# A change to a kernel

A Trainium2 kernel in Tile for eight cores. Each change is traced through the code before it is run; then its result is given, and at the end why.

## The inputs

From the reference program:

~~~python
D_MODEL = 1024
BATCH = 1
SEQ = 256
DEPTH = 1
CHUNK = 64
Q_BLOCK = 128
RWKV_WIDTH = D_MODEL // 2
RWKV_HEAD = 64
RWKV_HEADS = RWKV_WIDTH // RWKV_HEAD
DECAY_LORA = 64
AAA_LORA = 64
GATE_LORA = 128
DIFF_WIDTH = D_MODEL - RWKV_WIDTH
DIFF_HEAD = 64
DIFF_HEADS = DIFF_WIDTH // (2 * DIFF_HEAD)
MEM_LEN = 256
XATTN_HEADS = 4
XATTN_HEAD = D_MODEL // XATTN_HEADS
N_EXPERTS = 32
TOP_K = 4
D_FF = D_MODEL
SWIGLU_LIMIT = 7.0
SWIGLU_ALPHA = 1.702
MOE_BLOCK = 256
NORM_EPS = 1e-5
GN_EPS = 64e-5
RWKV_COL_SIZES = (RWKV_WIDTH, RWKV_WIDTH, RWKV_WIDTH, DECAY_LORA, AAA_LORA, GATE_LORA)
SHIFT_COLS = sum(RWKV_COL_SIZES)
IN_COLS = SHIFT_COLS + 3 * DIFF_WIDTH
kernel_name = "hybrid_rwkv7_diffattn_moe_block"
~~~

The reference program's inputs, by name, type and shape, before any split over the cores:

~~~text
x: bfloat16 [1, 256, 1024]
mem: bfloat16 [1, 256, 1024]
norm1_g: bfloat16 [1, 1024]
w_in: bfloat16 [1, 1024, 3328]
mu_shift: bfloat16 [1, 1792]
w0: bfloat16 [1, 512]
w2: bfloat16 [1, 64, 512]
a0: bfloat16 [1, 512]
a2: bfloat16 [1, 64, 512]
g2: bfloat16 [1, 128, 512]
k_k: bfloat16 [1, 512]
k_a: bfloat16 [1, 512]
r_k: bfloat16 [1, 8, 64]
lnx_g: bfloat16 [1, 512]
lnx_b: bfloat16 [1, 512]
lam_q1: bfloat16 [1, 64]
lam_k1: bfloat16 [1, 64]
lam_q2: bfloat16 [1, 64]
lam_k2: bfloat16 [1, 64]
subln_g: bfloat16 [1, 128]
w_out: bfloat16 [1, 1024, 1024]
norm2_g: bfloat16 [1, 1024]
mem_norm_g: bfloat16 [1, 1024]
wq_x: bfloat16 [1, 1024, 1024]
wkv_x: bfloat16 [1, 1024, 2048]
wo_x: bfloat16 [1, 1024, 1024]
norm3_g: bfloat16 [1, 1024]
router_w: bfloat16 [1, 1024, 32]
router_b: bfloat16 [1, 32]
moe_w1: bfloat16 [1, 32, 1024, 2048]
moe_b1: bfloat16 [1, 32, 2048]
moe_w2: bfloat16 [1, 32, 1024, 1024]
moe_b2: bfloat16 [1, 32, 1024]
final_g: bfloat16 [1024]
~~~

## The kernel

This version passes the check below. Parts that the changes do not touch are left out, as marked.

~~~python
import math
import ml_dtypes
import numpy as np
import concourse.bass as bass
from concourse import mybir
F32 = mybir.dt.float32
BF = mybir.dt.bfloat16
F16 = mybir.dt.float16
FR = mybir.dt.float32r
ACT = mybir.ActivationFunctionType
ALU = mybir.AluOpType
AX = mybir.AxisListType
G8 = [list(range(8))]
# ... lines 14 to 35 left out
def const_table():
    cols, off = [], {}
# ... lines 38 to 41 left out
        off[name] = (sum(c.shape[1] for c in cols), a.shape[1])
# ... lines 43 to 45 left out
    same = lambda n: (r // n) == (c // n)
# ... lines 47 to 71 left out
    add("jrep", (np.arange(4)[:, None] == (c // 32)).astype(np.float32))
    add("iota", np.tile(np.where(np.arange(64) < CAP, np.arange(64) + 1, -1000)[None, :], (128, 1)))
    add("own", (r // 16) == np.arange(8)[None, :])
    e4 = np.zeros((4, 4, 64))
    for e in range(4):
        e4[e, e] = 1
    add("e4", e4.reshape(4, 256))
    return np.concatenate(cols, 1), off
def kernel(tc, ins, outs):
    nc = tc.nc
    out = outs[0]
    V, S, P, T = nc.vector, nc.scalar, nc.gpsimd, nc.tensor
# ... lines 84 to 93 left out
    with (
        tc.tile_pool(name="keep", bufs=1) as kp,
        tc.tile_pool(name="w", bufs=4) as wp,
        tc.tile_pool(name="psA", bufs=5, space=bass.MemoryType.PSUM) as psA,
        tc.tile_pool(name="psB", bufs=3, space=bass.MemoryType.PSUM) as psB,
    ):
        def pa(shape=(128, 512), dt=F32, name="pa"):
            return psA.tile(list(shape), dt, name=name, tag="pa")
        def pb(shape=(128, 512), dt=F32, name="pb"):
            return psB.tile(list(shape), dt, name=name, tag="pb")
        kp0 = kp
        cstB = kp.tile([128, ctab.shape[1] - nsp], BF, name="cstB")
        def C(name, p0=0, p1=128):
            o, w = coff[name]
            return cstA[p0:p1, o : o + w] if o < nsp else cstB[p0:p1, o - nsp : o - nsp + w]
        pool_p1 = tc.tile_pool(name="p1", bufs=1)
        p1 = pool_p1.__enter__()
        cstA = p1.tile([128, nsp], BF, name="cstA")
        lda, ldp = nc.scalar.dma_start, nc.gpsimd.dma_start
        chain = []
        def gate(d, src):
            tc.add_manual_dep(
                d.ins, src.ins.name,
                mybir.DependencyInfo(mybir.DependencyClass.Sync, mybir.DependencyReason.DATA), reason="issue order",
            )
        def ld(depth=4, /, **kw):
            d = nc.sync.dma_start(**kw)
            if len(chain) >= depth:
                gate(d, chain[-depth])
            chain.append(d)
# ... lines 124 to 130 left out
        xt = kp.tile([128, 2, 1024], BF, name="xt")
        x = ins["x"]
        itab = kp.tile([128, 256], F16, name="itab_s")
        i16 = itab[:, 0:128]
        g1b = p1.tile([128, 1024], BF, name="g1b", tag="gain")
# ... lines 136 to 140 left out
        wA = p1.tile([128, 8, 832], BF, name="wA")
        pid2 = pid_sp // 2
        def ldw(dst, n, src, depth=4):
            ld(depth, out=wA[:, :, dst : dst + n], in_=win[:, :, bass.ds(src, n)])
# ... lines 145 to 149 left out
        lora = p1.tile([128, 2, 64], BF, name="lora")
        colb = kp.tile([128, 12], BF, name="colb")
        colc = kp.tile([128, 2], BF, name="colc")
# ... lines 153 to 164 left out
        for i, n in enumerate(("w2", "a2")):
# ... lines 166 to 170 left out
        g2w = p1.tile([128, 64], BF, name="g2w")
        ldp(out=colc[:, 0:1], in_=col(mu[1664:1792]))
        ldp(out=g2w[:], in_=ins["g2"][0])
        lamt = p1.tile([128, 4, 64], BF, name="lamt")
        for i, n in enumerate(["lam_q1", "lam_k1", "lam_q2", "lam_k2"]):
# ... lines 176 to 178 left out
        pool_pm = tc.tile_pool(name="pm", bufs=1, side="right")
        pm = pool_pm.__enter__()
        memt = pm.tile([128, 2, 1024], BF, name="memt")
        ld(out=memt[:], in_=ins["mem"][0].rearrange("(b p) f -> p b f", p=128))
        gmb = pm.tile([128, 1024], BF, name="gmb")
        ld(out=gmb[:], in_=ins["mem_norm_g"][0:1, :].partition_broadcast(128)[:, 0, :])
        wkv = ins["wkv_x"][0].rearrange("(k p) f -> p k f", p=128)
        wk = pm.tile([128, 8, 256], BF, name="wk")
        wv = pm.tile([128, 8, 256], BF, name="wv")
        ld(out=wk[:], in_=wkv[:, :, bass.ds(pid2 * 256, 256)])
        ld(out=wv[:], in_=wkv[:, :, bass.ds(pid2 * 256 + 1024, 256)])
        wout = p1.tile([128, 1024], BF, name="wout")
        ld(out=wout[0:64, :], in_=ins["w_out"][0, bass.ds(pid_sp * 64, 64), :])
        ld(out=wout[64:128, :], in_=ins["w_out"][0, bass.ds(pid_sp * 64 + 512, 64), :])
        wo = pm.tile([128, 2, 512], BF, name="wo")
        ld(out=wo[:], in_=ins["wo_x"][0].rearrange("(k p) f -> p k f", p=128))
        wq = kp.tile([128, 8, 256], BF, name="wq")
        ld(out=wq[:], in_=ins["wq_x"][0].rearrange("(k p) f -> p k f", p=128))
        g4 = pm.tile([4, 3, 256], BF, name="g4")
        for i, v in enumerate([ins["norm2_g"][0], ins["norm3_g"][0], ins["final_g"][:]]):
            lds(out=g4[:, i, :], in_=v.rearrange("(j f) -> j f", j=4))
        rw = kp.tile([128, 8, 32], BF, name="rw")
        lds(out=rw[:], in_=ins["router_w"][0].rearrange("(k p) f -> p k f", p=128))
        rbb = kp.tile([128, 32], BF, name="rbb")
        lds(out=rbb[:], in_=ins["router_b"][0:1, :].partition_broadcast(128)[:, 0, :])
        b1t = kp.tile([4, 2048], BF, name="b1t")
        lds(out=b1t[:], in_=ins["moe_b1"][0])
        b2t = kp.tile([4, 1024], BF, name="b2t")
        lds(out=b2t[:], in_=ins["moe_b2"][0])
        wunits = {}
        w1d, w2d = ins["moe_w1"][0], ins["moe_w2"][0]
        def load_unit(pool, key, tag, after=()):
            e, kind = key
            t = pool.tile([128, 8, 1024], BF, name=f"wu{e}{kind}", tag=tag)
            if kind == "g":
                src = w1d[e, :, 0:1024]
            elif kind == "l":
                src = w1d[e, :, 1024:2048]
            else:
                src = w2d[e]
            src = src.rearrange("(k p) f -> p k f", p=128)
            for q in range(8):
                if kind == "w":
# ... lines 222 to 224 left out
                d = ld(4, out=t[:, ks, cs], in_=src[:, ks, cs])
                if q < len(after) and after[q] is not None:
                    gate(d, after[q])
            wunits[key] = t
        order = []
        for kinds in (("g", "l"), ("w",)):
            for pr in range(2):
                order += [(e, kd_) for kd_ in kinds for e in (2 * pr, 2 * pr + 1)]
        for key in order[:4]:
            load_unit(wp, key, "wu")
        rsn = [0]
        def rsqrt(out, xin, n, eps=None, floor=None):
            rsn[0] += 1
            nm = f"rq{rsn[0]}"
            ta = kp.tile([128, n], F32, name=nm + "a")
            tb = kp.tile([128, n], F32, name=nm + "b")
            tp = kp.tile([128, n], F32, name=nm + "p")
            tx = kp.tile([128, n], F32, name=nm + "x")
            a, b, p, xx = ta[:], tb[:], tp[:], tx[:]
            if eps is not None:
# ... lines 245 to 249 left out
            )
            if n == 1:
                V.scalar_tensor_tensor(b, a, xx, a, op0=ALU.mult, op1=ALU.mult)
                V.tensor_scalar(p, b, 0.375, -1.25, op0=ALU.mult, op1=ALU.add)
                V.tensor_scalar(p, p, b, 1.875, op0=ALU.mult, op1=ALU.add)
                V.tensor_tensor(out, p, a, op=ALU.mult)
            else:
                V.tensor_tensor(b, a, a, op=ALU.mult)
                V.tensor_tensor(b, b, xx, op=ALU.mult)
                V.tensor_scalar(p, b, 0.375, -1.25, op0=ALU.mult, op1=ALU.add)
                V.tensor_tensor(p, p, b, op=ALU.mult)
# ... lines 261 to 267 stand in the diff
            xgs = []
            for b in range(2):
                xg = p1.tile([128, 1024], F16, name=nm + f"xg{b}", tag=f"xg{b}")
                mul.tensor_tensor(xg[:], src[:, b, :], gain[:], op=ALU.mult)
                xgs.append(xg)
            for b in range(2):
                xg = xgs[b]
                sq = p1.tile([128, 1024], BF, name=nm + "sq", tag="nsq")
# ... lines 276 to 282 stand in the diff
                S.copy(dst[:, 4:8, o : o + 128], ptv[:, 4:8, :])
            rsqrt(rs[:], ss[:], 2, eps=1e-5)
            for b in range(2):
                V.tensor_scalar(dg[:, b, :], i16, rs[:, b : b + 1], None, op0=ALU.mult)
            def bcast():
                ps = pb((128, 256), name=nm + "rb")
                T.matmul(ps[:], lhsT=onef[:], rhs=dg[:].rearrange("p a t -> p (a t)"), start=True, stop=True)
                return ps
            return rs, bcast
        xT1 = p1.tile([128, 8, 257], F16, name="xT1")
        V.memset(xT1[:, :, 0:1], 0.0)
        xrs, xrb = stats_T(xt, g1b, xT1, 1, "x", V, p1)
        def proj2m(c0s, name):
            ps = pa((128, len(c0s), 129), name=name)
            for i, c0 in enumerate(c0s):
                for k in range(8):
                    for h in range(2):
                        T.matmul(
                            ps[64 * h : 64 * h + 64, i, :], lhsT=wA[:, k, c0 : c0 + 64],
                            rhs=xT1[:, k, 128 * h : 128 * h + 129],
                            start=(k == 0), stop=(k == 7), tile_position=(0, 64 * h), skip_group_check=True,
# ... lines 304 to 312 left out
        def shift(t, i, m, name):
            a = p1.tile([128, 128], F32, name=name + "a", tag="sha", bufs=2)
            o = p1.tile([128, 128], F16, name=name)
            S.activation(a[:], t[:, i, 1:129], ACT.Copy, scale=omu[:, m : m + 1])
# ... lines 317 to 322 left out
        pdup = pb((128, 12), name="pdup")
# ... lines 324 to 331 left out
        S.copy(rsH[64:128, :], xrb[64:128, 127:256])
# ... lines 333 to 341 left out
        P.tensor_copy(blk[:], C("blk"))
        k_ = shift(proj2e(pk, "pk"), 0, 1, "k")
        S.copy(rsF[:, 1:257], xrb[:])
        sqk = p1.tile([128, 128], FR, name="sqk")
        S.activation(sqk[:], k_[:], ACT.Square, scale=cf[:, 7:8])
# ... lines 347 to 350 left out
        S.activation(thw[:], wd_[:], ACT.Tanh)
        plw = pa((128, 2, 128), name="plw")
        for i, src in enumerate((thw, ad_)):
            for h in range(2):
                hs = slice(64 * h, 64 * h + 64)
                plw_i = T.matmul(
                    plw[hs, i, :], lhsT=lora[hs, i, :], rhs=src[hs, :], start=True, stop=True,
                    tile_position=(64 * h, 64 * h), skip_group_check=True,
                )
        pss = pa((128, 2), name="pss")
# ... lines 361 to 364 left out
        for h in range(2):
            V.tensor_scalar(dgk[:, h, :], i16, inv[:, h : h + 1], None, op0=ALU.mult)
        pinv = pa((128, 128), name="pinv")
        for h in range(2):
            T.matmul(
                pinv[64 * h : 64 * h + 64, :], lhsT=onef[:, 0:64], rhs=dgk[:, h, :], start=True, stop=True,
                tile_position=(0, 64 * h), skip_group_check=True,
# ... lines 372 to 376 left out
        S.activation(sg[:, 0, :], plw[:, 0, :], ACT.Tanh, bias=half[:, 0:1], scale=0.5)
        S.activation(sg[:, 1, :], plw[:, 1, :], ACT.Tanh, bias=half[:, 1:2], scale=0.5)
# ... lines 379 to 381 left out
        V.tensor_tensor_scan(sc[:, 0, :], C("reset"), sig, 0.0, op0=ALU.mult, op1=ALU.add)
# ... lines 383 to 385 left out
        S.activation(en[:], sc[:, 0, :], ACT.Exp, scale=KAP)
        S.activation(ep[:], sc[:], ACT.Exp, scale=-KAP)
# ... lines 388 to 402 left out
        P.tensor_copy(F4[:, 0, :], KR[:, 0, :])
        e64 = ep[:, 0, :].rearrange("p (h t) -> p h t", h=2)[:, :, 63:64].to_broadcast([128, 2, 64])
        hv = lambda ap: ap.rearrange("p (h t) -> p h t", h=2)
        P.tensor_tensor(hv(F4[:, 2, :]), hv(Kh[:]), e64, op=ALU.mult)
        P.tensor_tensor(hv(F4[:, 1, :]), hv(Bh[:]), e64, op=ALU.mult)
        gm = p1.tile([128, 2, 4, 128], F16, name="gm")
        N_ = p1.tile([128, 2, 2, 128], F16, name="N1", tag="NN", bufs=2)
# ... lines 410 to 412 left out
        gmask = C("gmask").rearrange("p (o f) -> p o f", o=1)
        for j in range(2):
            js = slice(64 * j, 64 * j + 64)
            Al = pa((128, 128), name="Al")
            T.matmul(Al[:], lhsT=KR[js, 0, :], rhs=Bh[js, :], start=True, stop=True)
            V.tensor_tensor(N_[:, 1, j, :], Al[:], C("n16l"), op=ALU.mult)
            pg = pa((128, 512), name="pg")
# ... lines 420 to 422 left out
            V.tensor_tensor(N_[:, 0, j, :], pg[:, 0:128], C("n16u"), op=ALU.mult)
            Als.append(Al)
            pgs_.append(pg)
            gram_inst = mmi
        man.__exit__(None, None, None)
        Tc = p1.tile([128, 2, 2, 128], F16, name="T1", tag="TT", bufs=2)
        fl3 = lambda t: t[:].rearrange("p a b t -> p (a b) t")
        V.tensor_tensor(fl3(Tc), fl3(N_), bc3(i16, 4), op=ALU.add)
        for j in range(2):
            Al, pg = Als[j], pgs_[j]
            V.tensor_tensor(B1[:, j, :], Al[:], C("b1l"), op=ALU.mult)
            V.tensor_tensor(B2[:, j, :], Al[:], C("b2l"), op=ALU.mult)
# ... lines 435 to 440 left out
        ptk = pa((128, 4, 128), F16, name="ptk")
        for q, src in enumerate((F4[:, 0, :], F4[:, 1, :], F4[:, 2, :], v_[:])):
            T.transpose(ptk[:, q, :], src, i16)
        tk = p1.tile([128, 4, 2, 64], F16, name="tk")
        S.copy(tk[:].rearrange("p q j t -> p q (j t)"), ptk[:])
        tz = p1.tile([128, 2, 2, 64], F16, name="tz")
        V.memset(tz[:], 0.0)
        P.tensor_copy(tz[64:128, 0, :, :], tk[64:128, 1:3, 0, :])
        P.tensor_copy(tz[0:64, 1, :, :], tk[0:64, 1:3, 1, :])
        RH = p1.tile([128, 2, 2, 64], F16, name="RH")
        V.tensor_copy(RH[:, :, 0, :], ptk[:, 0, :].rearrange("p (j t) -> p j t", j=2))
        pav = pa((128, 2, 64), name="pav")
        for j in range(2):
            T.matmul(pav[:, j, :], lhsT=gm[:, j, 2, :], rhs=tk[:, 3, j, :], start=True, stop=True)
        S.copy(RH[:, :, 1, :], pav[:])
        def l2(t, a):
            return t[:, a].rearrange("p b t -> p (b t)")
        for lev in range(3):
            pu, pl = pa((128, 2, 128), name="pnu"), pa((128, 2, 128), name="pnl")
# ... lines 460 to 463 left out
            Nn = p1.tile([128, 2, 2, 128], F16, name=f"N{2 << lev}", tag="NN", bufs=2)
            V.tensor_copy(Nn[:, 0], pu[:])
            S.copy(Nn[:, 1], pl[:])
            N_ = Nn
            pu, pl = pa((128, 2, 128), name="ptu"), pa((128, 2, 128), name="ptl")
            T.matmul(pl[:].rearrange("p b t -> p (b t)"), lhsT=i16, rhs=l2(Tc, 1), start=True, stop=False, skip_group_check=True)
            for j in range(2):
                T.matmul(pl[:, j, :], lhsT=N_[:, 0, j, :], rhs=Tc[:, 1, j, :], start=False, stop=True, skip_group_check=True)
            for j in range(2):
                T.matmul(pu[:, j, :], lhsT=N_[:, 1, j, :], rhs=Tc[:, 0, j, :], start=True, stop=True)
            Tn = p1.tile([128, 2, 2, 128], F16, name=f"T{2 << lev}", tag="TT", bufs=2)
# ... lines 475 to 505 left out
        for j in range(2):
            T.matmul(
                pq[64 * j : 64 * j + 64, :], lhsT=nWG[:, j, 0, :], rhs=gm[:, j, 1, :], start=True, stop=True,
                tile_position=(0, 64 * j), skip_group_check=True,
# ... lines 510 to 512 left out
        for c in (1, 2):
            j = c // 2
            T.matmul(
                pct[64 * j : 64 * j + 64, :], lhsT=nWG[:, j, 0, :], rhs=tz[:, c - 1, 0, :], start=True, stop=True,
                tile_position=(0, 64 * j), skip_group_check=True,
# ... lines 518 to 520 left out
        for c in range(3):
            j, jn = c // 2, (c + 1) // 2
            o = slice(64 * jn, 64 * jn + 64)
            ph = pa((128, 64), name="ph")
# ... lines 525 to 528 left out
            kw = dict(tile_position=(0, 64 * jn), skip_group_check=True)
            T.matmul(ph[o, :], lhsT=tk_, rhs=tk[rs_, 3, j, :], start=True, stop=False, **kw)
            T.matmul(ph[o, :], lhsT=tb_, rhs=nWG[rs_, j, 1, :], start=False, stop=(c == 0), **kw)
            if c > 0:
# ... lines 533 to 537 left out
                T.matmul(
                    ph[o, :], lhsT=ctt[js, :], rhs=H[c], start=False, stop=True,
                    tile_position=(64 * j, 64 * jn), skip_group_check=True,
# ... lines 541 to 548 left out
        pbon = pa((128, 2), name="pbon")
# ... lines 550 to 553 left out
        for j in range(2):
            P.tensor_scalar(bvt[:, j, :], tk[:, 3, j, :], bon[:, j : j + 1], None, op0=ALU.mult)
        pgd = pb((128, 257), name="pgd")
        for k in range(8):
            pgi = T.matmul(pgd[:], lhsT=wA[:, k, 320:448], rhs=xT1[:, k, :], start=(k == 0), stop=(k == 7))
            if k == 0:
                gate(pgi, plw_i)
# ... lines 561 to 564 left out
        def proj(c0, m, name):
            ps = pb((128, 256), name=name)
# ... lines 567 to 569 left out
        ps = proj(448, 128, "pdq")
        for c in range(2):
            S.copy(qz[64 * c : 64 * c + 64, c, :], ps[64 * c : 64 * c + 64, :])
        ps = proj(576, 128, "pdk")
# ... lines 574 to 577 left out
        gate(V.tensor_copy(gdm[:, 0:1], colc[:, 0:1]), plw_i)
        gate(V.tensor_scalar(gdm[:, 1:2], colc[:, 0:1], -1.0, 1.0, op0=ALU.mult, op1=ALU.add), plw_i)
        sln = kp.tile([128, 1], F32, name="sln")
        gate(V.tensor_scalar(sln[64:128, :], colc[64:128, 1:2], 0.8, None, op0=ALU.mult), gram_inst)
        gda = p1.tile([128, 256], F32, name="gda")
        P.tensor_scalar(gda[:], gdt[:, 1:257], gdm[:, 1:2], None, op0=ALU.mult)
        V.scalar_tensor_tensor(gda[:], gdt[:, 0:256], gdm[:, 0:1], gda[:], op0=ALU.mult, op1=ALU.add)
        sgd = p1.tile([128, 256], F16, name="sgd")
        S.activation(sgd[:], gda[:], ACT.Tanh, scale=0.5)
        P.tensor_scalar(sgd[:], sgd[:], 0.5, 0.5, op0=ALU.mult, op1=ALU.add)
        pgg = pb((128, 256), name="pgg")
        T.matmul(pgg[0:64, :], lhsT=g2w[:], rhs=sgd[:], start=True, stop=True)
        gg = p1.tile([64, 256], F32, name="gg")
        S.copy(gg[:], pgg[0:64, :])
# ... lines 592 to 594 left out
        for j in range(2):
            py = pa((128, 64), name=f"py{j}")
            T.matmul(py[:], lhsT=gm[:, j, 3, :], rhs=tk[:, 3, j, :], start=True, stop=False, skip_group_check=True)
            for h in range(2):
# ... lines 599 to 601 left out
                T.matmul(
                    py[64 * h : 64 * h + 64, :], lhsT=QT[64 * j : 64 * j + 64, 64 * h : 64 * h + 64], rhs=H[c],
                    start=False, stop=False, skip_group_check=True, tile_position=(64 * j, 64 * h),
                )
            T.matmul(py[:], lhsT=gm[:, j, 1, :], rhs=nWG[:, j, 1, :], start=False, stop=True, skip_group_check=True)
            pys.append(py)
# ... lines 608 to 612 left out
        pyT = pa((64, 2, 256), F16, name="pyT")
        for j in range(2):
            yn = p1.tile([128, 64], F16, name=f"yn{j}")
            V.tensor_scalar(yn[:], pys[j][:], mv[:, j, 0:1], rsy[:, j : j + 1], op0=ALU.subtract, op1=ALU.mult)
            T.transpose(pyT[:, 1, 128 * j : 128 * j + 128], bvt[:, j, :], i16)
            T.transpose(pyT[:, 0, 128 * j : 128 * j + 128], yn[:], i16)
        o1 = p1.tile([64, 256], F32, name="o1")
        S.activation(o1[:], pyT[:, 0, :], ACT.Identity, scale=cf[0:64, 10:11], bias=cf[0:64, 11:12])
# ... lines 621 to 623 left out
        pvd = pb((128, 2, 128), name="pvd")
# ... lines 625 to 630 left out
        for b in range(2):
            S.activation(vd[:, b, :], pvd[:, b, :], ACT.Copy, scale=xrs[:, b : b + 1])
        lp = p1.tile([128, 2, 64], F32, name="lp")
        lv = lamt[:].rearrange("p (a b) f -> p a b f", b=2)
        gate(V.tensor_tensor(lp[:], lv[:, :, 0, :], lv[:, :, 1, :], op=ALU.mult), gram_inst)
# ... lines 636 to 641 left out
        um = C("umask")
# ... lines 643 to 649 left out
        for i in range(2):
            nk = 128 * (i + 1)
            psc = pb((128, 2, 256), name="psc")
            for c in range(2):
                if i == 1:
                    T.matmul(
                        psc[:, c, 0:128], lhsT=qz[:, c, 128:256], rhs=kd[:, 0:128],
                        start=True, stop=True, skip_group_check=True,
                    )
                T.matmul(
                    psc[:, c, nk - 128 : nk], lhsT=qz[:, c, 128 * i : 128 * i + 128], rhs=kd[:, nk - 128 : nk],
                    start=True, stop=False, skip_group_check=True,
                )
                T.matmul(
                    psc[:, c, nk - 128 : nk], lhsT=um[0:1, 0:128], rhs=um[0:1, 128:256],
                    start=False, stop=True, skip_group_check=True,
                )
            pscs.append(psc)
        for i in range(2):
# ... lines 669 to 675 left out
            for c in range(2):
                S.activation(
                    pe[:, c, 0:nk], psc[:, c, 0:nk], ACT.Exp, bias=mx[:, c : c + 1], scale=dsc[:, 0, i : i + 1],
# ... lines 679 to 687 left out
            pat = pb((128, 256), F16, name="pat")
            for kt in range(i + 1):
                T.transpose(pat[:, 128 * kt : 128 * kt + 128], at[:, 128 * kt : 128 * kt + 128], i16)
            aT = p1.tile([128, 256], F16, name=f"aT{i}")
            S.copy(aT[:, 0:nk], pat[:, 0:nk])
            po = pb((128, 128), name="po")
            for kt in range(i + 1):
                T.matmul(
                    po[:], lhsT=aT[:, 128 * kt : 128 * kt + 128], rhs=vd[:, kt, :], start=(kt == 0), stop=(kt == i)
                )
            od = p1.tile([128, 128], F32, name=f"od{i}")
            V.tensor_copy(od[:], po[:])
            osq = p1.tile([128, 128], F16, name=f"osq{i}")
            S.activation(osq[:], po[:], ACT.Square, scale=128.0**-0.5, accum_out=oss[:, i : i + 1])
            ods.append(od)
        rsqrt(ors[:], oss[:], 2, eps=1e-5)
        pot = pb((128, 256), F16, name="pot")
        for i in range(2):
            on = p1.tile([128, 64], F16, name=f"on{i}")
# ... lines 707 to 721 stand in the diff
        sx = kp.tile([128, 2, 32], BF, name="sx")
        for b in range(2):
            V.tensor_scalar(sx[:, b, :], C(f"sum{b}"), own[:], None, op0=ALU.mult)
        s1 = kp.tile([128, 2, 1024], F16, name="s1")
# ... lines 726 to 736 stand in the diff
        lg = kp.tile([128, 33], F32, name="lg")
        P.memset(lg[:], 0.0)
        lgr = kp.tile([128, 8, 33], F32, name="lgr")
        pool_w2 = tc.tile_pool(name="w2p", bufs=3, reuse_waits="tile")
        wp2 = pool_w2.__enter__()
        pool_p2 = tc.tile_pool(name="p2", bufs=1, reuse_waits="tile")
        kp = pool_p2.__enter__()
        r1 = kp.tile([128, 2, 1024], F16, name="r1")
        def alltoall(dst, src):
            fl = lambda t: (t if isinstance(t, bass.AP) else t[:]).rearrange("p b f -> p (b f)")
            with tc.collective(replica_groups=G8, shared_outs=[fl(dst)], sems=1) as cc:
                (recv,) = cc.sems
                inc = cc.remote_dma_broadcast_einops(
                    fl(dst), fl(src), remote_sem=recv, rearrange="R (S p) f -> S (R p) f"
                )
                cc.wait_inc(recv, inc, acquire=[fl(dst)])
                return cc.last_trigger
        tr1 = alltoall(r1, s1)
        load_unit(wp2, order[4], "wu2")
        p2 = kp
        def row_rs(hsrc, nm):
            sq = p2.tile([128, 256], BF, name=nm + "sq")
            ssf = p2.tile([128, 1], F32, name=nm + "ss")
            S.activation(sq[:], hsrc[:], ACT.Square, accum_out=ssf[:])
            return rs_from(ssf, nm)
        def rs_from(ssf, nm):
            rs = p2.tile([128, 1], F32, name=nm + "rs")
            ps = pa((128, 1), name=nm + "ps")
# ... lines 765 to 767 left out
        bjf = kp0.tile([128, 128], F32, name="bjf")
        P.tensor_copy(bjf[:], C("bj"))
        def sum4(recv, pieces, extra=None):
            ps = pa((128, 256), name="psum4")
            for j in range(4):
                o = ps[32 * j : 32 * j + 32, :]
                mm = [(lh, rh) for lh, rh in pieces(j)]
                for n, (lh, rh) in enumerate(mm):
                    T.matmul(o, lhsT=lh, rhs=rh, start=(n == 0), stop=(n == len(mm) - 1), tile_position=(0, 32 * j))
            return ps
        ph1 = sum4(
            r1,
            lambda j: [(sx[:, b, :], xt[:, b, 256 * j : 256 * j + 256]) for b in range(2)]
            + [(C(f"sum{b}"), r1[:, b, 256 * j : 256 * j + 256]) for b in range(2)],
        )
        h1n = kp.tile([128, 256], F16, name="h1n")
        V.tensor_tensor(h1n[:], ph1[:], gj[:, 0, :], op=ALU.mult)
        h1 = kp.tile([128, 256], F32, name="h1")
        S.copy(h1[:], ph1[:])
        def rowT(src, nm):
            ps = pa((128, 2, 128), F16, name=nm + "p")
            for k in range(2):
                T.transpose(ps[:, k, :], src[:, 128 * k : 128 * k + 128], i16)
            t = kp.tile([128, 2, 128], F16, name=nm)
            V.tensor_copy(t[:], ps[:])
            return t
# ... lines 794 to 805 stand in the diff
        vmT = pm.tile([128, 2, 256], F16, name="vmT")
        def mem_kv():
            for wt, dst in ((wk, kmT), (wv, vmT)):
                for d in range(2):
                    ps = pb((128, 256), name="pkv")
                    for k in range(8):
                        T.matmul(
                            ps[:], lhsT=wt[:, k, 128 * d : 128 * d + 128], rhs=memT[:, k, :], start=(k == 0), stop=(k == 7)
                        )
                    if dst is kmT:
                        V.tensor_tensor(dst[:, d, :], ps[:], rsM[:], op=ALU.mult)
                    else:
                        S.copy(dst[:, d, :], ps[:])
        mem_kv()
        vp = kp0.tile([128, 2, 512], F16, name="vp")
        for kt in range(2):
            ps = pb((128, 512), name="pvp")
            for d in range(2):
                T.matmul(
                    ps[:], lhsT=vmT[:, d, 128 * kt : 128 * kt + 128], rhs=wo[:, d, :], start=(d == 0), stop=(d == 1)
                )
            S.activation(vp[:, kt, :], ps[:], ACT.Copy, scale=mrs[:, kt : kt + 1])
# ... lines 828 to 841 stand in the diff
        qT = kp.tile([128, 2, 256], F16, name="qT")
        for d in range(2):
            ps = pa((128, 256), name="pqx")
            for k in range(8):
                j, blk = k // 2, k % 2
                rv = HT[:, :, blk, j, :].rearrange("p r (b q) -> p b r q", b=2)
                T.matmul(
                    ps[:].rearrange("p (b r q) -> p b r q", b=2, r=8), lhsT=wq[:, k, 128 * d : 128 * d + 128], rhs=rv,
                    start=(k == 0), stop=(k == 7),
                )
            (S.copy if d else V.tensor_copy)(qT[:, d, :], ps[:])
        pxs = pa((128, 2, 256), name="pxs")
# ... lines 854 to 863 left out
        for b in range(2):
            S.activation(
                xe[:, b, :], pxs[:, b, :], ACT.Exp, bias=xm[:, b : b + 1], scale=rsq_[:, 0, b : b + 1], accum_out=xsum[:, b : b + 1]
            )
        V.reciprocal(xsum[:], xsum[:])
        pxt = pb((128, 2, 2, 128), F16, name="pxt")
        for b in range(2):
            for kt in range(2):
                T.transpose(pxt[:, b, kt, :], xe[:, b, 128 * kt : 128 * kt + 128], i16)
# ... lines 873 to 876 left out
        for b in range(2):
            ps = pa((128, 512), name="pxo")
            for kt in range(2):
                T.matmul(ps[:], lhsT=xT[:, b, kt, :], rhs=vp[:, kt, :], start=(kt == 0), stop=(kt == 1))
            if b:
                S.activation(s2[:, b, :], ps[:], ACT.Copy, scale=xsum[:, b : b + 1])
            else:
                V.tensor_scalar(s2[:, b, :], ps[:], xsum[:, b : b + 1], None, op0=ALU.mult)
        tr3 = alltoall(r2, s2)
        load_unit(wp2, order[6], "wu2")
        load_unit(wp3, order[7], "wu3")
        load_unit(wp3, order[8], "wu3")
        ph2 = sum4(
            r2, lambda j: [(C(f"hs{j // 2}{b}"), r2[:, b, 256 * (j % 2) : 256 * (j % 2) + 256]) for b in range(2)]
        )
        V.tensor_tensor(h2[:], ph2[:], h1[:], op=ALU.add)
        h2g = kp.tile([128, 256], F16, name="h2g")
# ... lines 894 to 907 stand in the diff
            j, bk = k // 2, k % 2
# ... lines 909 to 915 stand in the diff
            p2 = kp = mp
            for key in order[9:]:
                load_unit(wp, key, "wu")
            m8 = mp.tile([128, 2, 8], F32, name="m8")
            for b in range(2):
                V.max(m8[:, b, :], lgr[:, b, 0:32])
            lo = lgr[:, 0:2, bass.ds(pid_v * 4, 4)]
            mk = mp.tile([128, 2, 4], BF, name="mk")
            V.tensor_tensor(mk[:], lo, m8[:, :, 3:4].to_broadcast([128, 2, 4]), op=ALU.is_ge)
            ppos = pb((128, 2, 4), name="ppos")
            T.matmul(ppos[:, 0, :], lhsT=C("triu"), rhs=mk[:, 0, :], start=True, stop=True, skip_group_check=True)
            T.matmul(ppos[:, 1, :], lhsT=C("triu"), rhs=mk[:, 1, :], start=True, stop=False, skip_group_check=True)
            T.matmul(ppos[:, 1, :], lhsT=C("ones"), rhs=mk[:, 0, :], start=False, stop=True, skip_group_check=True)
            cnt = mp.tile([128, 1], mybir.dt.int32, name="cnt")
            posm = mp.tile([128, 8], F32, name="posm")
            V.tensor_tensor(
# ... lines 932 to 937 stand in the diff
                for b in range(2):
                    for e in range(4):
                        q = 4 * b + e
                        eng.tensor_scalar(
                            dst[:, q, :], iota, pos[:, q : q + 1], w(b, e), op0=ALU.is_equal, op1=ALU.mult
                        )
            w_rs = lambda b, e: lgr[:, b, 32:33]
            make_sel(sel, posm, w_rs, V)
            xg = mp.tile([128, 8, 256], F16, name="xg")
            sel2 = sel[:].rearrange("p (b e) f -> p b (e f)", b=2)
            def gather():
                for q in range(4):
                    ps = pa((128, 2, 256), name="pxg")
                    for bk in range(2):
                        for b in range(2):
                            T.matmul(
                                ps[:, bk, :], lhsT=r3[:, 2 * q + b, 128 * bk : 128 * bk + 128], rhs=sel2[:, b, :],
                                start=(b == 0), stop=(b == 1),
                            )
                    (S.copy if q % 2 else V.tensor_copy)(xg[:, 2 * q : 2 * q + 2, :], ps[:])
            gather()
            eo = mp.tile([128, 2, 8], F32, name="eo")
            nm8 = mp.tile([128, 2], F32, name="nm8")
            V.tensor_scalar(nm8[:], m8[:, :, 0], -1.0, None, op0=ALU.mult)
            gs = mp.tile([128, 2], F32, name="gs")
            lof = mp.tile([128, 2, 4], F32, name="lof")
# ... lines 964 to 968 left out
            gl = mp.tile([128, 2, 4], F32, name="gl")
# ... lines 970 to 973 left out
            gsel = mp.tile([128, 8, 64], F16, name="gsel")
            glh = mp.tile([128, 2, 4], F32, name="glh")
            V.tensor_scalar(glh[:], gl[:], 0.5, None, op0=ALU.mult)
            w_gl = lambda b, e: glh[:, b, e : e + 1]
            make_sel(gsel, posm, w_gl, P)
            gsT = mp.tile([128, 2, 2, 128], F16, name="gsT")
            def slots_T(dst):
                pgs = pb((128, 2, 2, 128), F16, name="pgs")
                gsf = gsel[:].rearrange("p (b r e) f -> p b r (e f)", b=2, r=2)
                for pr in range(2):
                    for b in range(2):
                        T.transpose(pgs[:, pr, b, :], gsf[:, b, pr, :], i16)
                S.copy(dst[:], pgs[:])
            slots_T(gsT)
            glb = mp.tile([128, 2, 4], F16, name="glb")
            V.tensor_copy(glb[:], gl[:])
            pgl = pb((4, 2, 128), F16, name="pgl")
            for b in range(2):
                T.transpose(pgl[:, b, :], glb[:, b, :], i16)
# ... lines 993 to 999 stand in the diff
                P.memset(t, 0.0)
            rA = [h16(wq[:, 4 * hf : 4 * hf + 4, :].rearrange("p a f -> p (a f)")) for hf in range(2)]
            h3 = kmT[:].rearrange("p a f -> p (a f)").bitcast(F32)
# ... lines 1003 to 1049 stand in the diff
                for k in range(8):
                    for ei, e in enumerate(es):
                        T.matmul(
                            ps[64 * ei : 64 * ei + 64, :], lhsT=aT[:, k, 64 * ei : 64 * ei + 64],
                            rhs=wt(e)[:, k, cs],
                            start=(k == 0), stop=(k == 7), skip_group_check=True, tile_position=(0, 64 * ei),
                        )
# ... lines 1057 to 1063 stand in the diff
                aT2 = mp.tile([128, 8, 128], F16, name="aT2")
# ... lines 1065 to 1070 stand in the diff
                    make_sel(gsel, posm, w_gl, P)
                    gather()
# ... lines 1073 to 1079 stand in the diff
                            layer2(es, aT2, ys[pr], hf, lambda e: wbuf[e % 2])
                    for hf in range(2):
                        for b in range(2):
                            ps = pa((128, 512), name="pcx")
                            for q in range(2):
                                T.matmul(
                                    ps[:], lhsT=gsT2[:, q, b, :], rhs=ys[q][:, 512 * hf : 512 * hf + 512],
# ... lines 1087 to 1092 stand in the diff
                y = ys[pr]
                for hf in range(2):
                    cs = slice(512 * hf, 512 * hf + 512)
                    layer2(es, aT, y, hf, lambda e: wunits[(e, "w")])
                    if pr == 0:
                        continue
                    for b in range(2):
                        ps = pa((128, 512), name="pcb")
                        T.matmul(ps[:], lhsT=glT[:, b, :], rhs=b2t[:, cs], start=True, stop=False)
                        if b:
                            T.matmul(ps[:], lhsT=i16, rhs=sA[hf][:, b, :], start=False, stop=False)
                        for q in range(2):
                            T.matmul(ps[:], lhsT=gsT[:, q, b, :], rhs=ys[q][:, cs], start=False, stop=(q == 1))
                        if b:
                            S.copy(sA[hf][:, b, :], ps[:])
                        else:
                            V.tensor_tensor(sA[hf][:, b, :], ps[:], sA[hf][:, b, :], op=ALU.add)
                    alltoall(rA[hf], sA[hf])
                    js = slice(64 * hf, 64 * hf + 64)
                    for j in (2 * hf, 2 * hf + 1):
                        for b in range(2):
                            T.matmul(
                                ph3[32 * j : 32 * j + 32, :], lhsT=C(f"sum{b}"),
                                rhs=rA[hf][:, b, 256 * (j % 2) : 256 * (j % 2) + 256],
                                start=(b == 0), stop=(b == 1), tile_position=(0, 32 * j), skip_group_check=True,
# ... lines 1118 to 1121 left out
            fin = mp.tile([128, 256], BF, name="fin")
            V.scalar_tensor_tensor(fin[:], h3, rs4[:], gj[:, 2, :], op0=ALU.mult, op1=ALU.mult)
            r4 = s1[:].rearrange("p b (c f) -> p (b c) f", c=4).bitcast(BF)
            with tc.collective(replica_groups=G8, shared_outs=[r4], sems=1) as cc:
                (recv,) = cc.sems
                inc = cc.remote_dma_broadcast_einops(
                    r4, fin[:], remote_sem=recv, repeat="R (i p) f -> S (R p) i f", sizes={"p": 16}
                )
                cc.wait_inc(recv, inc, acquire=[r4])
# ... lines 1131 to 1138 left out
~~~

## The check

Each version is built for the chip and then run in the instruction-level simulator with its race detector on. The run must end, and the outputs must be finite and agree with the reference within bounds. A version can fail by a data race, a semaphore race, a deadlock, NaN or inf, wrong values, a read of memory that it has not written, or a refusal by the build. The simulator fills memory that was never written with NaN and refuses most reads of bytes that still belong to an earlier tile. Tile gives a tile its slot at its first write; tiles of one tag take their slots in the order in which the code first writes them, while other ready work may be reordered; a deadlock over slots is found when the kernel is built. The race detector takes semaphore waits and drains, with what follows from them, as order. Queue order serves between TensorE's matmuls and transposes, except in the row-tile case below; on another engine it does not order a compute instruction's write after an earlier compute instruction's read, whatever the distance. It also counts as data races, when nothing orders them, two engines on one PSUM bank and 32-partition quadrant, reads included; two matmuls from different row tiles of one tiling mode into one bank and quadrant; and two Pool instructions in which different Q7 cores both read or both write the same 16 partitions, the cores being counted from each operand's start partition. A wait on an engine's compute instruction covers its earlier compute instructions. Most reads of SBUF or PSUM bytes last written under another tensor's name are refused, padding included.

## Change 1, to the kernel above

~~~diff
--- before.py
+++ after.py
@@ -261,7 +261,7 @@
                 V.scalar_tensor_tensor(out, p, 1.875, a, op0=ALU.add, op1=ALU.mult)
         def bc3(ap, n):
             return ap.rearrange("p (o f) -> p o f", o=1).to_broadcast([128, n, 128])
-        def stats_T(src, gain, dst, off, nm, mul, p1):
+        def stats_T(src, gain, dst, off, nm, mul, p1, after=None):
             ss = p1.tile([128, 2], F32, name=nm + "ss")
             rs = p1.tile([128, 2], F32, name=nm + "rs")
             dg = p1.tile([128, 2, 128], F32, name=nm + "dg", tag="dg")
@@ -276,7 +276,9 @@
                 S.activation(sq[:], src[:, b, :], ACT.Square, scale=1.0 / 32, accum_out=ss[:, b : b + 1])
                 pt = pb((128, 1024), F16, name=nm + "pt")
                 for k in range(8):
-                    T.transpose(pt[:, 128 * k : 128 * k + 128], xg[:, 128 * k : 128 * k + 128], i16)
+                    ti = T.transpose(pt[:, 128 * k : 128 * k + 128], xg[:, 128 * k : 128 * k + 128], i16)
+                    if after is not None and k == 0:
+                        gate(ti, after)
                 ptv = pt[:].rearrange("p (k t) -> p k t", k=8)
                 o = off + 128 * b
                 V.tensor_copy(dst[:, 0:4, o : o + 128], ptv[:, 0:4, :])
@@ -707,15 +709,6 @@
             V.tensor_scalar(on[:], ods[i][:, bass.ds(pidh_v * 64, 64)], ors[:, i : i + 1], None, op0=ALU.mult)
             T.transpose(pot[64:128, 128 * i : 128 * i + 128], on[:], i16)
         V.tensor_scalar(yT[64:128, :], pot[64:128, :], sln[64:128, :], None, op0=ALU.mult)
-        memT = pm.tile([128, 8, 256], F16, name="memT")
-        mrs, mrb = stats_T(memt, gmb, memT, 0, "m", P, pm)
-        rsM = pm.tile([128, 256], F32, name="rsM")
-        S.copy(rsM[:], mrb()[:])
-        gj = kp0.tile([128, 3, 256], BF, name="gj")
-        for i in range(3):
-            ps = pb((128, 256), name="pgj")
-            T.matmul(ps[:], lhsT=C("jrep", 0, 4), rhs=g4[:, i, :], start=True, stop=True)
-            S.copy(gj[:, i, :], ps[:])
         own = kp.tile([128, 1], F32, name="own")
         oo = coff["own"][0]
         gate(V.tensor_copy(own[:], cstB[:, bass.ds(pid_v + oo - nsp, 1)]), kd_inst)
@@ -726,11 +719,21 @@
         for b in range(2):
             for hf in range(2):
                 ps = pa((128, 512), name="pout")
-                T.matmul(
+                oi = T.matmul(
                     ps[:], lhsT=yT[:, 128 * b : 128 * b + 128], rhs=wout[:, 512 * hf : 512 * hf + 512],
                     start=True, stop=True,
                 )
                 (S.copy if hf else V.tensor_copy)(s1[:, b, 512 * hf : 512 * hf + 512], ps[:])
+                out_i = oi
+        gj = kp0.tile([128, 3, 256], BF, name="gj")
+        for i in range(3):
+            ps = pb((128, 256), name="pgj")
+            gate(T.matmul(ps[:], lhsT=C("jrep", 0, 4), rhs=g4[:, i, :], start=True, stop=True), out_i)
+            S.copy(gj[:, i, :], ps[:])
+        memT = pm.tile([128, 8, 256], F16, name="memT")
+        mrs, mrb = stats_T(memt, gmb, memT, 0, "m", P, pm, out_i)
+        rsM = pm.tile([128, 256], F32, name="rsM")
+        S.copy(rsM[:], mrb()[:])
         pool_p1.__exit__(None, None, None)
         h2 = kp.tile([128, 256], F32, name="h2")
         r3 = kp.tile([128, 8, 256], F16, name="r3")
@@ -794,12 +797,17 @@
         hT = rowT(h1n, "hT")
         HT = kp.tile([128, 8, 2, 4, 32], F16, name="HT")
         htf = HT[:].rearrange("p r k j t -> p r (k j t)")
-        with tc.collective(replica_groups=G8, shared_outs=[htf], sems=1) as cc:
-            (recv,) = cc.sems
-            inc = cc.remote_dma_broadcast_einops(
-                htf, hT[:].rearrange("p k t -> p (k t)"), remote_sem=recv, repeat="R p f -> S p R f"
-            )
-            cc.wait_inc(recv, inc, acquire=[htf])
+        rs2 = row_rs(h1, "n2")
+        rsx = kp.tile([128, 8, 1], F32, name="rsx")
+        with tc.collective(replica_groups=G8, shared_outs=[htf, rsx[:]], sems=2) as cc:
+            ih = cc.remote_dma_broadcast_einops(
+                htf, hT[:].rearrange("p k t -> p (k t)"), remote_sem=cc.sems[0], repeat="R p f -> S p R f"
+            )
+            ir = cc.remote_dma_broadcast_einops(
+                rsx[:], rs2[:], remote_sem=cc.sems[1], repeat="R (i p) f -> S (R p) i f", sizes={"p": 16}
+            )
+            cc.wait_inc(cc.sems[0], ih, acquire=[htf])
+            cc.wait_inc(cc.sems[1], ir, acquire=[rsx[:]])
             tr2 = cc.last_trigger
         load_unit(wp2, order[5], "wu2")
         kmT = kp0.tile([128, 2, 256], F16, name="kmT")
@@ -828,14 +836,6 @@
         pool_pm.__exit__(None, None, None)
         pool_w3 = tc.tile_pool(name="w3", bufs=2, side="right", reuse_waits="tile")
         wp3 = pool_w3.__enter__()
-        rs2 = row_rs(h1, "n2")
-        rsx = kp.tile([128, 8, 1], F32, name="rsx")
-        with tc.collective(replica_groups=G8, shared_outs=[rsx[:]], sems=1) as cc:
-            (recv,) = cc.sems
-            inc = cc.remote_dma_broadcast_einops(
-                rsx[:], rs2[:], remote_sem=recv, repeat="R (i p) f -> S (R p) i f", sizes={"p": 16}
-            )
-            cc.wait_inc(recv, inc, acquire=[rsx[:]])
         rsq_ = kp.tile([128, 2, 2], F32, name="rsq_")
         V.tensor_scalar(rsq_[:, 0, :], rsx[:, 0:2, 0], 0.0625, None, op0=ALU.mult)
         V.tensor_scalar(rsq_[:, 1, :], rsx[:, 0:2, 0], -0.0625, None, op0=ALU.mult)
@@ -894,14 +894,7 @@
         V.tensor_tensor(h2g[:], h2[:], gj[:, 1, :], op=ALU.mult)
         xT3 = rowT(h2g, "xT3")
         rs3 = row_rs(h2, "n3")
-        def bcast_rows(dst, src):
-            with tc.collective(replica_groups=G8, shared_outs=[dst[:]], sems=1) as cc:
-                (recv,) = cc.sems
-                inc = cc.remote_dma_broadcast_einops(
-                    dst[:], src[:], remote_sem=recv, repeat="R (i p) f -> S (R p) i f", sizes={"p": 16}
-                )
-                cc.wait_inc(recv, inc, acquire=[dst[:]])
-        bcast_rows(r3, h2g)
+        rows = "R (i p) f -> S (R p) i f"
         plg = pb((128, 32), name="plg")
         R = slice(0, 32)
         for k in range(8):
@@ -909,7 +902,11 @@
             T.matmul(plg[R, :], lhsT=xT3[:, bk, 32 * j : 32 * j + 32], rhs=rw[:, k, :], start=(k == 0), stop=(k == 7))
         V.scalar_tensor_tensor(lg[R, 0:32], plg[R, :], rs3[R], rbb[R], op0=ALU.mult, op1=ALU.add)
         V.tensor_copy(lg[R, 32:33], rs3[R])
-        bcast_rows(lgr, lg)
+        with tc.collective(replica_groups=G8, shared_outs=[r3[:], lgr[:]], sems=2) as cc:
+            i3 = cc.remote_dma_broadcast_einops(r3[:], h2g[:], remote_sem=cc.sems[0], repeat=rows, sizes={"p": 16})
+            il = cc.remote_dma_broadcast_einops(lgr[:], lg[:], remote_sem=cc.sems[1], repeat=rows, sizes={"p": 16})
+            cc.wait_inc(cc.sems[0], i3, acquire=[r3[:]])
+            cc.wait_inc(cc.sems[1], il, acquire=[lgr[:]])
         pool_p2.__exit__(None, None, None)
         kp = kp0
         with tc.tile_pool(name="m", bufs=1, reuse_waits="tile") as mp:
@@ -932,6 +929,7 @@
                 posm[:].rearrange("p (b e) -> p b e", b=2), ppos[:], mk[:], op=ALU.mult
             )
             V.tensor_reduce(cnt[96:128, :], ppos[96:128, 1, :], axis=AX.X, op=ALU.max)
+            big = nc.values_load(cnt[127:128, 0:1], min_val=0, max_val=256)
             iota = C("iota")
             sel = mp.tile([128, 8, 64], F16, name="sel")
             def make_sel(dst, pos, w, eng):
@@ -993,7 +991,6 @@
             glT = mp.tile([4, 2, 128], F16, name="glT")
             S.copy(glT[:], pgl[:])
             e4 = C("e4", 0, 4).rearrange("p (e f) -> p e f", e=4)
-            aTs = []
             h16 = lambda ap: ap.bitcast(F16).rearrange("p (b f) -> p b f", b=2)
             sA = [h16(xt[:, hf, :]) for hf in range(2)]
             for t in sA:
@@ -1003,47 +1000,52 @@
             sq4 = onef[:].bitcast(BF)
             ss4 = mp.tile([128, 1], F32, name="ss4")
             ph3 = psB.tile([128, 256], F32, name="ph3", tag="pb")
-            def layer1(es, wt, aT=None, load=None):
-                hp = {}
-                for kind in ("g", "l"):
-                    co = 0 if kind == "g" else 1024
-                    if load is not None:
-                        load(kind)
-                    tl = [pa((128, 512), name="phh") for _ in range(2)]
+            def up(es, kind, wt, load=None):
+                co = 0 if kind == "g" else 1024
+                if load is not None:
+                    load(kind)
+                tl = [pa((128, 512), name="phh") for _ in range(2)]
+                for hf in range(2):
+                    for ei, e in enumerate(es):
+                        T.matmul(
+                            tl[hf][64 * ei : 64 * ei + 64, :], lhsT=e4[:, e, :],
+                            rhs=b1t[:, co + 512 * hf : co + 512 * hf + 512],
+                            start=True, stop=False, skip_group_check=True, tile_position=(0, 64 * ei),
+                        )
+                for k in range(8):
                     for hf in range(2):
                         for ei, e in enumerate(es):
                             T.matmul(
-                                tl[hf][64 * ei : 64 * ei + 64, :], lhsT=e4[:, e, :],
-                                rhs=b1t[:, co + 512 * hf : co + 512 * hf + 512],
-                                start=True, stop=False, skip_group_check=True, tile_position=(0, 64 * ei),
+                                tl[hf][64 * ei : 64 * ei + 64, :], lhsT=xg[:, k, 64 * e : 64 * e + 64],
+                                rhs=wt(e, kind)[:, k, 512 * hf : 512 * hf + 512],
+                                start=False, stop=(k == 7), skip_group_check=True, tile_position=(0, 64 * ei),
                             )
-                    for k in range(8):
-                        for hf in range(2):
-                            for ei, e in enumerate(es):
-                                T.matmul(
-                                    tl[hf][64 * ei : 64 * ei + 64, :], lhsT=xg[:, k, 64 * e : 64 * e + 64],
-                                    rhs=wt(e, kind)[:, k, 512 * hf : 512 * hf + 512],
-                                    start=False, stop=(k == 7), skip_group_check=True, tile_position=(0, 64 * ei),
-                                )
-                    hp[kind] = tl
-                aT = mp.tile([128, 8, 128], F16, name="aT", tag="aT", bufs=2) if aT is None else aT
+                return tl
+            def swish(tl, ths=None):
+                r = []
                 for hf in range(2):
                     gmn = mp.tile([128, 512], F32, name="gmn", tag="gmn", bufs=2)
-                    V.tensor_scalar(gmn[:], hp["g"][hf][:], 7.0, None, op0=ALU.min)
-                    th = mp.tile([128, 512], F32, name="th", tag="th", bufs=2)
-                    S.activation(th[:], gmn[:], ACT.Tanh, scale=0.851)
-                    V.scalar_tensor_tensor(th[:], th[:], 1.0, gmn[:], op0=ALU.add, op1=ALU.mult)
+                    V.tensor_scalar(gmn[:], tl[hf][:], 7.0, None, op0=ALU.min)
+                    th = mp.tile([128, 512], F32, name="th", tag="th", bufs=2)[:] if ths is None else ths[hf]
+                    S.activation(th, gmn[:], ACT.Tanh, scale=0.851)
+                    V.scalar_tensor_tensor(th, th, 1.0, gmn[:], op0=ALU.add, op1=ALU.mult)
+                    r.append(th)
+                return r
+            def gated(th, tl, aT):
+                for hf in range(2):
                     ln = mp.tile([128, 512], F32, name="ln", tag="ln", bufs=1)
-                    V.tensor_scalar(ln[:], hp["l"][hf][:], 7.0, -7.0, op0=ALU.min, op1=ALU.max)
+                    V.tensor_scalar(ln[:], tl[hf][:], 7.0, -7.0, op0=ALU.min, op1=ALU.max)
                     ac = mp.tile([128, 512], F16, name="ac", tag="ac", bufs=2)
-                    V.scalar_tensor_tensor(ac[:], ln[:], 1.0, th[:], op0=ALU.add, op1=ALU.mult)
+                    V.scalar_tensor_tensor(ac[:], ln[:], 1.0, th[hf], op0=ALU.add, op1=ALU.mult)
                     pt = pb((128, 4, 128), F16, name="pact")
                     for k in range(4):
                         T.transpose(pt[:, k, :], ac[:, 128 * k : 128 * k + 128], i16)
                     S.copy(aT[:, 4 * hf : 4 * hf + 4, :], pt[:])
-                return aT
-            for pr in range(2):
-                aTs.append(layer1((2 * pr, 2 * pr + 1), lambda e, kind: wunits[(e, kind)]))
+            aTs = [mp.tile([128, 8, 128], F16, name=f"aT_{i}") for i in range(2)]
+            wu = lambda e, kind: wunits[(e, kind)]
+            gated(swish(up((0, 1), "g", wu)), up((0, 1), "l", wu), aTs[0])
+            th1 = swish(up((2, 3), "g", wu))
+            tl1 = up((2, 3), "l", wu)
             def layer2(es, aT, y, hf, wt):
                 cs = slice(512 * hf, 512 * hf + 512)
                 ps = pa((128, 512), name="pyy")
@@ -1057,7 +1059,6 @@
                 S.copy(y[:, 512 * hf : 512 * hf + 256], ps[:, 0:256])
                 V.tensor_copy(y[:, 512 * hf + 256 : 512 * hf + 512], ps[:, 256:512])
             ys = [vp[:].rearrange("p a f -> p (a f)"), mp.tile([128, 1024], F16, name="y1")[:]]
-            big = nc.values_load(cnt[127:128, 0:1], min_val=0, max_val=256)
             with tc.If(big > CAP):
                 wbuf = [wp2.tile([128, 8, 1024], BF, name=f"wx{i}", tag="wu2") for i in range(2)]
                 gsT2 = mp.tile([128, 2, 2, 128], F16, name="gsT2")
@@ -1065,6 +1066,8 @@
                 def wx(e, kind):
                     src = {"g": w1d[e, :, 0:1024], "l": w1d[e, :, 1024:2048], "w": w2d[e]}[kind]
                     nc.sync.dma_start(out=wbuf[e % 2][:], in_=src.rearrange("(k p) f -> p k f", p=128))
+                scr = wp2.tile([128, 8, 1024], BF, name="wx2", tag="wu2")
+                thb = [scr[:, 4 * i : 4 * i + 1, :].rearrange("p a f -> p (a f)").bitcast(F32) for i in range(2)]
                 with tc.For_i(0, 256 // CAP - 1, iteration_sync="reg_based"):
                     V.tensor_scalar(posm[:], posm[:], -float(CAP), None, op0=ALU.add)
                     make_sel(sel, posm, w_rs, V)
@@ -1073,7 +1076,10 @@
                     slots_T(gsT2)
                     for pr in range(2):
                         es = (2 * pr, 2 * pr + 1)
-                        layer1(es, lambda e, kind: wbuf[e % 2], aT2, lambda kind: [wx(e, kind) for e in es])
+                        wb = lambda e, kind: wbuf[e % 2]
+                        lw = lambda kind: [wx(e, kind) for e in es]
+                        thx = swish(up(es, "g", wb, lw), thb)
+                        gated(thx, up(es, "l", wb, lw), aT2)
                         for e in es:
                             wx(e, "w")
                         for hf in range(2):
@@ -1087,6 +1093,7 @@
                                     start=(q == 0), stop=(q == 1),
                                 )
                             V.tensor_tensor(sA[hf][:, b, :], ps[:], sA[hf][:, b, :], op=ALU.add)
+            gated(th1, tl1, aTs[1])
             for pr in range(2):
                 es = (2 * pr, 2 * pr + 1)
                 aT = aTs[pr]
~~~

### Trace

1. Hunks in order.
   - `stats_T` gains `after`; its k=0 transpose may be gated.
   - The memT, rsM and gj blocks leave the place before `own` and return after the `pout` matmuls, gated on `out_i` (tag pb, pools pm and kp0).
   - The HT and rsx broadcasts share one collective with two semaphores. `row_rs(h1, "n2")` moves up, and the later rsx collective is removed.
   - The r3 and lgr broadcasts share one collective with two semaphores.
   - `values_load(cnt...)` moves from just before `tc.If` to just after `cnt` is written.
   - `layer1` is split into `up`, `swish` and `gated`. Pair 1's `gated` runs after the If.
   - `scr`, a third tile of tag wu2, holds the loop's `th` values.

2. Gated transposes. `gate(ti, after)` covers k=0 only. Could k=1..7 run early and take a pb slot out of turn? They would write disjoint 256-byte pieces of `pt` (8 × 128 × 2 = 2048 bytes, one bank), so an early write harms no data. Tag pb is first written in code order, and the three `pgj` tiles come first in code, each gated on `out_i`. `pt` therefore follows them. `out_i` needs yT, wout and a pa slot. yT comes from `pot`, a pb tile earlier in code. No gated pb tile stands before something that `out_i` needs, so no cycle forms.

3. Moved reads. `C("jrep", 0, 4)` may lie in cstA, which is a tile of p1. The new block ends before `pool_p1.__exit__`, so cstA is alive either way. `memt`, `gmb` and `g4` are in pm, which exits after `vp`. `i16` is a slice of the keep tile itab. `onef` is used again much later as `sq4`, so it outlives p1. `gj` is first read by `h1n`, after its three S.copy writes. `memT`, `rsM` and `mrs` are first read in `mem_kv` and the vp loop, also later. Each tile stays in the same pool with the same size, so the space total does not grow.

4. First merged collective. `rs2 = row_rs(h1, "n2")` needs h1, written by `S.copy(h1[:], ph1[:])` above it. `p2 = kp` was set before that, so its tiles go into pool p2 as before. `rsx` [128, 8, 1] has the same shape, and the einops string is unchanged: 8 ranks × 16 = 128 partitions, i = 8. Could one wait be met by the other transfer's increments? HT increments `cc.sems[0]` and is waited with `ih`. rsx increments `cc.sems[1]` and is waited with `ir`. The two counts never mix. Both destinations are in `shared_outs`. The old code needed rsx only before `rsq_`, which now comes later still. `rs2` depends on no received HT data, so no rank's send waits for a peer's send in this collective.

5. Second merged collective. r3's source is h2g, and lgr's source is lg. lg comes from plg, xT3 and rs3, all local. The send of r3 may now be delayed until lg is ready, but nothing in lg reads r3. The first reads of r3 (gather) and lgr (`V.max`) come after the waits on both semaphores. lg was fully memset by Pool before `lg[R, ...]` was written, so the whole 128-partition source is written.

6. Early `values_load`. It reads `cnt[127:128, 0:1]`, and `V.tensor_reduce` writes cnt[96:128] on the line above. Could it block a load that it needs? The loads of `order[9:]`, (1,w), (2,w) and (3,w), wait for wu slots held by (0,g), (1,g), (0,l) and (1,l). Those are released by the matmuls of `up((0, 1), ...)`, which come after the load of `big` in code. cnt depends on ppos, mk and lgr, none of which needs the wu loads. PE's path to the up matmuls needs cnt and xg, besides the weights, biases and constants loaded earlier in code. A cycle would need the register load to act as a fence for all older work. Nothing printed states that it does, though its internals are not shown.

7. PSUM tag pa, five slots. For pair 0, g takes 2 and l takes 2. For pair 1, g needs 2: one slot is free, and the other comes from pair 0's g, which swish has read. Its l tiles take slots as pair 0's g and l are read. Entering the If, only `tl1` holds slots, 2 of 5, because its readers are after the If.
   - In the loop, `pxg` uses the other 3.
   - `up(es, "g")` takes 2, leaving 1.
   - `up(es, "l")` takes that 1 for hf=0. Its hf=1 tile waits for a g tile.
   - The argument order `swish(up(es, "g", wb, lw), thb)`, then `up(es, "l", wb, lw)`, puts the V reads that free g first. Those reads need nothing from l.
   - `pyy` and `pcx` need one slot at a time, and the l tiles are freed by `gated`.

   The same holds for pr=1 and for later trips (256 // CAP − 1 of them). Holding `tl1` does not starve the loop.

8. SBUF tags across the If. `th` has bufs=2: pair 0's two are released by `gated(..., aTs[0])`, and `th1` then takes both and keeps them. Would the loop ask for a third? `ths=thb` bypasses the tag, since `... if ths is None else ths[hf]` makes no th tile. `gmn` (2) is free after each swish. `ln` (1) and `ac` (2) are used only in `gated`, and pair 1's gated is after the loop. So no tile of these tags is held across it.

9. `scr`. Tag wu2 has 3 slots, used by order[4] = (2,g), order[5] = (3,g) and order[6] = (2,l). All three are last read by `up((2, 3), ...)`, traced before the If. wbuf takes two and scr the third, which is exactly 3. If `up` for pair 1 had stood after the If, this would hang; the line `tl1 = up((2, 3), "l", wu)` stands before it. Each `thb[i]` is 1024 bf16 = 2048 bytes = 512 float32, at byte offset 0 or 8192 and disjoint. `S.activation(th, ...)` writes all 512 before the V read, so no leftover weight bytes are read. The operands th and gmn are both SBUF tiles starting at partition 0, so the Vector engine hazard with different quadrants described in the Trainium skill's VectorE page does not apply.

10. State overwritten by the loop. `gather()` rewrites xg; `tl1` was computed earlier and gated does not read xg. posm, sel and gsel change, but gsT was made before. `ys` is written in the loop and again by the final layer2, whose WAR is tracked. aTs[0] and aTs[1] are separate mp tiles, while the loop writes aT2. aTs[1] is written by `gated(th1, tl1, aTs[1])` before layer2 reads it. The two names replace one tag with bufs=2, so the bytes are equal.

11. `gated` with pb: pact takes one slot at a time. `ph3` gets its slot at its first write in the last loop, after this gated, so three pb slots suffice. Its V ops read at most one PSUM tensor each (`tl[hf]`), while `ln` and `th[hf]` are SBUF. The banks of tl1 are tracked as live tiles, so no other tile shares them with another engine.

12. Weighing. No step gives a failure. The riskiest new accesses are the PSUM tiles `tl1` held over the If, closed by swish freeing g before the l tiles need a fourth slot, and `scr` in the third wu2 slot, closed by pair 1's `up` before the If. What remains is the early register load and the builder's handling of two semaphores in one collective, where a hang would be the likeliest form. The forecast is a pass.

Verdict before the run: it passes the check (chance of passing: 79 in 100).

### Result

The version deadlocked.

~~~text
concourse.bass_interp.DeadlockException: Deadlock detected!
Tile pxg_1566 (needed by I-1531, BassTileConditionalBlock from kernel.py::1062) is waiting for a slot of tag 'pa' of pool 'psA' (bufs=5); only 2 of that tag's slots are held (by phh_1492, phh_1493), but this control-flow block can't start until as many are free as its body uses.
If the tiles on a line above must be live at the same time, raise bufs= for their tag or give some of them another tag.
Core 0, ins I-1909, InstTensorScalarPtr from kernel.py::1037 deadlocked waiting for instruction I-1843, InstTensorScalarPtr from kernel.py::1037 to start in instruction I-1909
Core 0, ins I-1911, InstTensorScalarPtr from kernel.py::1039 deadlocked waiting for instruction I-1909, InstTensorScalarPtr from kernel.py::1037 to complete in instruction I-1911
Core 0, ins I-1911, InstTensorScalarPtr from kernel.py::1039 deadlocked waiting for instruction I-1845, InstTensorScalarPtr from kernel.py::1039 to start in instruction I-1911
Core 0, ins I-1913, InstMatmult from kernel.py::1042 deadlocked waiting for instruction I-1911, InstTensorScalarPtr from kernel.py::1039 to complete in instruction I-1913
Core 0, ins I-1913, InstMatmult from kernel.py::1042 deadlocked waiting for instruction I-1847, InstMatmult from kernel.py::1042 to start in instruction I-1913
Core 0, ins I-1914, InstMatmult from kernel.py::1042 deadlocked waiting for instruction I-1911, InstTensorScalarPtr from kernel.py::1039 to complete in instruction I-1914
Core 0, ins I-1914, InstMatmult from kernel.py::1042 deadlocked waiting for instruction I-1847, InstMatmult from kernel.py::1042 to start in instruction I-1914
Core 0, ins I-1915, InstMatmult from kernels/tile
~~~

## Trying a fix

The message says that the conditional block cannot start until as many slots of tag `pa` are free as its body uses, and that only `phh_1492` and `phh_1493` are held. Two of five are held, so three free slots are too few. The body writes four `pxg` tiles and two pairs of `phh`, and therefore asks for more than three. The held pair is `tl1`: `up` writes it before the If, and its readers stand in `gated(th1, tl1, aTs[1])` after the If, which waits for the block. Step 7 counted tile by tile inside the loop, but the claim is made at entry. That line's place set off the fault. A repair can read `tl1` before the If; moving `up` instead would keep expert weights in tag wu2 and meet a rewritten `xg`. The message is cut.

~~~diff
--- before.py
+++ after.py
@@ -1046,5 +1046,5 @@
             gated(swish(up((0, 1), "g", wu)), up((0, 1), "l", wu), aTs[0])
             th1 = swish(up((2, 3), "g", wu))
-            tl1 = up((2, 3), "l", wu)
+            gated(th1, up((2, 3), "l", wu), aTs[1])
             def layer2(es, aT, y, hf, wt):
                 cs = slice(512 * hf, 512 * hf + 512)
@@ -1094,5 +1094,4 @@
                                 )
                             V.tensor_tensor(sA[hf][:, b, :], ps[:], sA[hf][:, b, :], op=ALU.add)
-            gated(th1, tl1, aTs[1])
             for pr in range(2):
                 es = (2 * pr, 2 * pr + 1)
~~~

With both l tiles read before the If, no `pa` slot is held at its entry, as in the kernel before the change. No tile is added, so the space total stays. `scr` makes the body claim all three wu2 slots, but pair 1's matmuls have released them by then. Faults hidden so far could lie in the two collectives with two semaphores or in the early register load. A pass remains likelier. Chance of passing: 84 in 100.

The patched version passed the check.

The run confirms that nothing else failed the check once `tl1` was read before the If; it was not on a chip. The cause's "two pairs of `phh`" counts one pass of `for pr in range(2)`; the body writes four pairs, besides `pyy` and `pcx`. The patch cures the fault and gives up running pair 1's `gated` behind the If. `th1` ends there too, so `scr` and `thb` could go.

## Why change 1 failed

The rule that decides comes from the message: a control-flow block starts only when as many slots are free as its body uses. The message does not print that number. It is not the count of tiles written: the patched body writes twenty of tag `pa`, which has five slots, and passes. The runs show only that three free slots are too few and that five are enough. The readers of `tl1` could not slip ahead of the block, because the `gated` in the loop writes its `ln`, `ac` and `pact` tiles earlier in the code. Before the change, `layer1` read its own l tiles, and both calls for the resident weights stood before the If.

On a chip. The build stops while the instructions are being ordered, so no program exists and nothing reaches a chip.

The trace in hindsight. Step 7 went wrong. It let the body enter with 3 free slots and recycle them tile by tile, ending "Holding `tl1` does not starve the loop." It assumed, without checking, that slots inside the If are granted as in straight code. The step's own walk, with g taking two slots and l two more, should have prompted the question of what the block claims on entry.

Step 8 counted held tiles of `ln` and `ac` but not their order: the loop's `gated` precedes the outer one in code, which pins `tl1`'s release behind the block. Step 11 saw the same for `pact` only as a slot count. Step 12 named the right tiles, `tl1` over the If, then closed them with step 7. It placed the remaining risk in `values_load` and the two-semaphore collectives, which the patched version keeps as they were and passes with.

To carry over. When a change leaves a tile live across a `tc.If`, compare the slots still free in its tag with what the whole body uses on entry. Check too whether the tile's release shares a tag's write order with tiles inside the body.
